# Hybrid block: compressed attention, linear recurrent unit and squared-ReLU MLP

A Trainium2 kernel in Tile, and a series of changes to it. Each change is traced through the code, then its result is given.

The kernel splits most fp32 matmul operands into a `hi` and a `lo` part, and `unit_mm` sums three matmuls per slice (hi·hi, lo·hi, hi·lo) in one PSUM tile. The `MID` string orders the middle part: `k` and `v` build the compression inputs `tc_`, each `c` advances `cmp_units` by one step with one `chi`/`clo` entry from `cconv`, `g` runs a gate unit, and `S` and `T` start the attention lanes. Lanes are generators that `tick()` advances between matmuls, with delayed work in `deferred`. Many low-part subtracts go through `late`, from which `pump(n)` issues all but the newest `n`. Tiles come from tagged pools such as `w` (10 slots), `R` (16) and `tmp` (13); Tile hands out the slots in the order of first writes and places the semaphores.

## The inputs

The reference program's inputs, by name, type and shape:

~~~text
x: float32 [1, 512, 1024]
norm1_w: float32 [1, 1024]
w_in: float32 [1, 1024, 5400]
cmp_pos_k: float32 [1, 32, 64]
cmp_pos_v: float32 [1, 32, 64]
cmp_k_w1: float32 [1, 2048, 256]
cmp_k_w2: float32 [1, 256, 64]
cmp_v_w1: float32 [1, 2048, 256]
cmp_v_w2: float32 [1, 256, 64]
conv_w: float32 [1, 4, 1024]
conv_b: float32 [1, 1024]
lru_w_a: float32 [1, 16, 64, 64]
lru_b_a: float32 [1, 1024]
lru_w_i: float32 [1, 16, 64, 64]
lru_b_i: float32 [1, 1024]
lru_lambda: float32 [1, 1024]
w_up_attn: float32 [1, 512, 1024]
w_up_rnn: float32 [1, 1024, 1024]
w_out: float32 [1, 1024, 1024]
norm2_w: float32 [1, 1024]
mlp_w1: float32 [1, 1024, 4096]
mlp_w2: float32 [1, 4096, 1024]
final_norm_w: float32 [1024]
~~~

## The kernel

This version passes the check below. Parts that the changes do not touch are left out, as marked.

~~~python
from contextlib import ExitStack
import concourse.bass as bass
import concourse.tile as tile
from concourse import mybir
from concourse._compat import with_exitstack
F32 = mybir.dt.float32
F32R = mybir.dt.float32r
BF16 = mybir.dt.bfloat16
NW = 10
AF = mybir.ActivationFunctionType
OP = mybir.AluOpType
AX = mybir.AxisListType
P = 128
S = 512
D = 1024
KD = D // P
NH = 8
NG = 2
DH = 64
NT = S // P
NCB = 32
EPS = 1e-6
ASC = DH ** -0.5
NEG = -1e30
FT = 32
CDF = 1
NTMP = 13
NWARM = 10
DMA_AHEAD = 5
CONV_AHEAD = 2
AV_LAG = 2
PORD = (1, 5, 6, 2, 7, 4, 3)
PLAST = (1, 5, 6, 2, 7, 4, 3)
PW = (1, 5, 6, 2, 7, 4, 3)
UORD = (0, 4, 1, 5, 2, 6, 3, 7)
WLO = "dd" * 14
HSEQ = "0PP1PP2PP3P"
TD = 2
QL = 6
YPOOL = (0,)
ML = 6
HLO = "dd"
ELO = "dd" * 7
LLO = "dd" * 14
PARTS = 2
MID = "kvgccccSTgcccc"
EAHEAD = (0, 0)
HPT = "mm"
HQD = 4
KPD = 3
XSTEP = 2
XN = 3
SCT = "av"
CDEL = 0
GSTEP = (2,) * 13 + (1,) * 3
VEC = {}
_o = 0
for _n, _w in (("n1", 8), ("n2", 8), ("cw", 32), ("cb", 8), ("ba", 8), ("bi", 8), ("lam", 8)):
    VEC[_n] = (_o, _o + _w)
    _o += _w
NVEC = _o
RORDER = [(0, 0)] + [x for c in range(1, 8) for x in ((0, c), (1, c - 1))] + [(1, 7)]
@with_exitstack
def kernel_body(ctx: ExitStack, tc: tile.TileContext, a, out: bass.AP):
    nc = tc.nc
    pe, act, dve, pool, sp = nc.tensor, nc.scalar, nc.vector, nc.gpsimd, nc.sync
    const = ctx.enter_context(tc.tile_pool(name="const", bufs=1))
    ring = ctx.enter_context(tc.tile_pool(name="ring", bufs=1))
    wpool = ctx.enter_context(tc.tile_pool(name="wpool", bufs=3))
    tmp = ctx.enter_context(tc.tile_pool(name="tmp", bufs=NTMP))
    small = ctx.enter_context(tc.tile_pool(name="small", bufs=4))
    psum = ctx.enter_context(tc.tile_pool(name="psum", bufs=2, space=bass.MemoryType.PSUM))
    ctx.enter_context(tc.manual_schedule(engines={nc.tensor.engine, nc.sync.engine}))
    early = tc.manual_schedule(engines={pe.engine, sp.engine, act.engine, dve.engine, pool.engine})
    early.__enter__()
    def f(x):
        return x.bitcast(F32)
    RING = {"X": 16, "A": 8, "B": 8, "R": 16, "T": 8}
    def rt(tag, name, dt=F32):
        return ring.tile([P, S], dt, name=name, tag=tag, bufs=RING[tag])
    def tt(name, shape=None, dt=F32):
        return tmp.tile(shape or [P, S], dt, name=name, tag="tmp")
    def wt(name, dt=F32R):
        return wpool.tile([P, 1024], dt, name=name, tag="w", bufs=NW)
    def pt(tag, name, shape=None):
        return psum.tile(shape or [P, S], F32, name=name, tag=tag)
    def st(name, shape):
        return small.tile(shape, F32, name=name)
    warm = const.tile([P, S], BF16, name="warm")
    dve.memset(warm, 0.0)
    tiny = const.tile([P, 1], F32, name="tiny")
# ... lines 92 to 96 left out
    vec = const.tile([P, NVEC], F32, name="vec")
    sp.dma_start(vec, a["vec"])
    def v(n, c, k=1):
        o = VEC[n][0] + c * k
        return vec[:, o:o + k]
    jobs = []
    hw = set()
    def job(src, n=1024, lo="dd", hi="aa", by="sw"):
        if by == "hw":
            hw.add(len(jobs))
        jobs.append((src, n, lo + hi))
# ... lines 108 to 111 left out
    VK = ((0, 3), (3, 6), (6, 8))
# ... lines 113 to 123 left out
    WHEAD = len(jobs)
# ... lines 125 to 127 left out
    CH = [[2 * n, 2 * n + 1] for n in range(6)] + [[12, 13, 14, 15]]
    NC = len(CH)
    CH = dict(enumerate(CH), w=[100, 101, 102, 103])
# ... lines 131 to 136 left out
    LHEAD = len(jobs) + len(units) - 14
# ... lines 138 to 146 left out
    def load(n):
        src, w, _ = jobs[n]
        if n in hw:
            raws[n] = const.tile([P, 1024], F32, name="vraw", tag="big", bufs=2) if n > 5 else wt("wraw", F32)
            sp.dma_start(raws[n][:, :w], src)
        else:
            raws[n] = wt("whi")
            pool.dma_start(raws[n][:, :w], src)
    def conv(n):
        src, w, _ = jobs[n]
        if n in hw:
            hi, lo = wt("whi"), wt("wlo")
            q = w // 2
            for m in range(2):
                sl = slice(m * q, (m + 1) * q)
                act.copy(hi[:, sl], raws[n][:, sl])
                pump(1, lambda sl=sl: dve.tensor_tensor(
                    lo[:, sl], raws[n][:, sl], f(hi[:, sl]), op=OP.subtract))
            pump(0)
        else:
            hi, lo = raws[n], wt("wlo")
            act.activation(lo[:, :w], f(hi[:, :w]), AF.Copy, scale=-1.0)
            pool.dma_start(lo[:, :w], src, accum_op=OP.add)
        convs[n] = (hi, lo)
        done.add(n)
    done = set()
    def dma_to(i):
        while nxt["dma"] <= min(i, len(jobs) - 1):
# ... lines 175 to 197 left out
            nxt["dma"] += 1
    def split(hi, lo, src, eng="d", he="a"):
        if he == "a":
            act.copy(hi, src)
        else:
            dve.tensor_copy(hi, src)
        (pool if eng == "p" else dve).tensor_tensor(lo, src, f(hi), op=OP.subtract)
# ... lines 205 to 228 left out
    RPOS = {0: [(0, 0)], 1: [(0, 1)], 2: [(1, 1)], 3: [(1, 0)]}
    RW = {0: [(0, 0)], 1: [(0, 1)], 2: [(1, 1), (1, 0)]}
    if PW[1] == 2:
        RW = {0: [(0, 0)], 1: [(1, 0)], 2: [(0, 1), (1, 1)]}
    RLAST = {0: [(0, 0)], 1: [(0, 1)], 2: [(1, 1), (1, 0)]}
    BUSE = {1: (0, 0), 5: (0, 0), 6: (0, 0), 7: (0, 1), 2: (1, 0), 4: (0, 0), 3: (1, 1)}
    PREP = {5: ((0, 0), (0, 1), (0, 0)), 6: ((0, 0), (1, 1), (0, 0)), 7: ((0, 1), (1, 1), (0, 1)),
            4: ((0, 0), (1, 0), (0, 0))}
    AFTER = {1: (5,), 5: (6, 7), 6: (4,)}
    braw = {}
    def p_dma(n, prod, u):
        last = n == NC - 1
        pos = (PW if n == "w" else PLAST if last else PORD).index(prod)
        prs = CH[n][2 * u:2 * u + 2]
        if n == "w":
            if pos == 2 and u == 0:
                for x, y in RW[2][::-1] if RW[2][0] == (1, 1) else RW[2]:
                    for pr in CH[n]:
                        braw[pr, x, y] = rt("R", f"braw{pr}_{x}{y}")
            for x, y in RW.get(pos, ()):
                if pos < 2:
                    r = wt("wraw", F32)
                for m, pr in enumerate(prs):
                    if pos < 2:
                        braw[pr, x, y] = r[:, m * S:(m + 1) * S]
                    sp.dma_start(braw[pr, x, y], a["wo"][pr - 100, x, y])
            return
        for x, y in (RLAST if last else RPOS).get(pos, ()):
            for pr in prs:
                r = rt("R" if last and x else "B", f"braw{pr}_{x}{y}")
                sp.dma_start(r, a["w2"][pr * 2 + x, y])
                braw[pr, x, y] = r
    def p_conv(key, m, hi, lo, eng):
        n, prod, u = key
        pr = CH[n][2 * u + m]
        split(hi, lo, braw[(pr,) + BUSE[prod]], eng)
        for nx in AFTER.get(prod, ()):
            o, i0, i1 = (braw[(pr,) + k] for k in PREP[nx])
            dve.tensor_tensor(o, i0, i1, op=OP.subtract)
    def wnext():
        i = nxt["use"]
        nxt["use"] += 1
        if ahead[0]:
            conv_to(i)
            dma_to(i + ahead[0])
            conv_to(i + ahead[1], PARTS)
        return convs.pop(i) if i in convs else raws[i]
    lanes = []
    late = []
    def pump(n, fn=None):
        if fn:
            late.append(fn)
        while len(late) > n:
            late.pop(0)()
    ahead = list(EAHEAD)
    deferred = []
    step = [3]
    slot = [0]
    def defer(n, fn):
        deferred.append((slot[0] + n, fn))
    def tick():
        slot[0] += 1
        due = [x for x in deferred if x[0] <= slot[0]]
        deferred[:] = [x for x in deferred if x[0] > slot[0]]
        for _, fn in due:
            fn()
        for ln in list(lanes):
            if next(ln, "end") == "end":
                lanes.remove(ln)
    def drain():
        while lanes or deferred:
            tick()
    xT = [None] * KD
    dma_to(3)
    xq = {}
    for i in range(NT):
        for c in range(2):
            xq[i, c] = tt(f"xq{i}{c}")
            sp.dma_start(xq[i, c], a["xt"][i, c])
    posr = const.tile([P, 2, 16], F32, name="posr")
    sp.dma_start(posr, a["pos"])
    craw = []
    def c_load():
        t = const.tile([P, 1024], F32, name=f"craw{len(craw)}", tag="big", bufs=2)
        sp.dma_start(t, a["cw1"][len(craw)])
        craw.append(t)
    ones = const.tile([P, P], F32, name="ones")
    dve.memset(ones, 1.0)
    ident = const.tile([P, P], F32, name="ident")
    pool.affine_select(ident, ones, pattern=[[-1, P]], compare_op=OP.is_equal, fill=0.0,
                       base=0, channel_multiplier=1)
    mhalf = const.tile([P, NT], F32, name="mhalf")
    dve.memset(mhalf, -0.5)
    def ss_pow(ps, nt, name, r):
        ms = st(name + "_ms", [P, nt])
        dve.tensor_tensor(ms, ps[:, :, 0], ps[:, :, 1], op=OP.add)
        dve.tensor_scalar(ms, ms, 1.0 / D, EPS, op0=OP.mult, op1=OP.add)
        pool.tensor_tensor(r, ms, mhalf[:, :nt], op=OP.pow)
        return r
    def ss_bcast(r, nt, name):
        pb = pt("av", name + "_b", [P, nt * P])
        for i in range(nt):
            pe.matmul(pb[:, i * P:(i + 1) * P], lhsT=r[:, i:i + 1].to_broadcast([P, P]), rhs=ident,
                      start=(i == 0), stop=True, skip_group_check=True)
        return pb
    o1 = tt("o1", [P, NT, NCB])
    pool.memset(o1, 1.0)
    m01 = const.tile([P, NT, NCB], F32, name="m01")
    pool.affine_select(m01, o1, pattern=[[P, NT], [-16, NCB]], compare_op=OP.is_ge, fill=0.0,
                       base=-31, channel_multiplier=1)
    mneg = const.tile([P, NT, NCB], F32, name="mneg")
    tri = const.tile([P, P], BF16, name="tri")
    pool.affine_select(tri, warm[:, 0:P], pattern=[[-1, P]], compare_op=OP.is_ge, fill=NEG,
                       base=0, channel_multiplier=1)
    identb = const.tile([P, P], BF16, name="identb")
    uc = const.tile([P, 8], F32, name="uc")
    ac = const.tile([P, 8], F32, name="ac")
    hb = const.tile([P, 16], F32, name="hb")
    def constants():
        dve.tensor_scalar(mneg, m01, 1e30, -1e30, op0=OP.mult, op1=OP.add)
        dve.tensor_copy(identb, ident)
        o = VEC["ba"][0]
        dve.tensor_scalar(hb, vec[:, o:o + 16], 0.5, None, op0=OP.mult)
        lam = vec[:, VEC["lam"][0]:VEC["lam"][1]]
        ez, sv, s2, ser = (st(n, [P, 8]) for n in ("ez", "sv", "s2", "ser"))
        dve.scalar_tensor_tensor(ez, lam, -1.0, lam, op0=OP.mult, op1=OP.max)
        act.activation(ez, ez, AF.Exp, scale=-1.0)
        yield
        dve.tensor_scalar(sv, ez, 2.0, None, op0=OP.add)
        dve.reciprocal(sv, sv)
        dve.tensor_tensor(sv, ez, sv, op=OP.mult)
        dve.tensor_tensor(s2, sv, sv, op=OP.mult)
        yield
        dve.tensor_scalar(ser, s2, 1.0 / 17, None, op0=OP.mult)
        for n in (15, 13, 11, 9, 7, 5, 3):
            dve.scalar_tensor_tensor(ser, ser, 1.0 / n, s2, op0=OP.add, op1=OP.mult)
# ... lines 365 to 369 left out
        dve.scalar_tensor_tensor(ser, ser, 2.0, s2, op0=OP.mult, op1=OP.add)
        dve.tensor_scalar(uc, ser, 2.0, None, op0=OP.mult)
        dve.tensor_scalar(ac, ser, -4.0, None, op0=OP.mult)
    sel = const.tile([P, DH], F32, name="sel")
    pool.tensor_tensor(sel, ident[:, 0:DH], ident[:, DH:P], op=OP.add)
    consts = constants()
    ssq1 = const.tile([P, NT, 2], F32, name="ssq1")
    qps = [pt("mm", "q0"), pt("mm", "q1"), pt("s", "q2"), pt("s", "q3")]
    rb = const.tile([P, S], F32, name="rb")
    xwh, xwl, wq = [], [], []
    for k in range(KD):
        if k % 2 == 0:
            raw = raws[k // 2]
            wh2 = wt("whi")
            wl2 = wt("wlo")
            nxt["use"] += 1
            nxt["conv"] += 1
        hs = slice((k % 2) * S, (k % 2 + 1) * S)
        xh = rt("R", f"xwh{k}", F32R)
        xl = rt("R", f"xwl{k}", F32R)
        act.copy(wh2[:, hs], raw[:, hs])
        act.activation(xh, xT[k], AF.Identity, scale=v("n1", k))
        dve.tensor_tensor(wl2[:, hs], raw[:, hs], f(wh2[:, hs]), op=OP.subtract)
        dve.scalar_tensor_tensor(xl, xT[k], v("n1", k), f(xh), op0=OP.mult, op1=OP.subtract)
        xwh.append(xh)
        xwl.append(xl)
        wq.append((wh2[:, hs], wl2[:, hs]))
        next(consts, None)
    for i in range(NT):
        for c in range(2):
            act.activation(xq[i, c], xq[i, c], AF.Square, accum_out=ssq1[:, i, c:c + 1])
    rc = const.tile([P, NT], F32, name="rc")
    rch = const.tile([P, NT], F32, name="rch")
    for k in range(KD):
        for t in range(3):
            for j in range(4):
                cs = slice(j * P, (j + 1) * P)
                l_, r_ = ((wq[k][0], xwh[k]), (wq[k][1], xwh[k]), (wq[k][0], xwl[k]))[t]
                pe.matmul(qps[j], lhsT=l_[:, cs], rhs=r_, start=(k == 0 and t == 0),
                          stop=(k == KD - 1 and t == 2))
        if k == 5:
            conv(4)
            rs_ = ss_pow(ssq1, NT, "n1", rc)
            dve.tensor_scalar(rch, rc, 0.5, None, op0=OP.mult)
        if k == 5:
            conv(5)
        if k == 6:
            rb_ps = ss_bcast(rs_, NT, "n1")
            act.copy(rb, rb_ps)
            conv(6)
            conv(7)
            load(9)
            load(8)
            c_load()
        if k == 1:
            load(4)
            load(5)
            load(6)
            load(7)
    nxt["use"], nxt["conv"] = 4, max(4, nxt["conv"])
    xnh, xnl = [], []
    for k in range(KD):
        xnh.append(rt("X", f"xnh{k}", F32R))
        xnl.append(rt("X", f"xnl{k}", F32R))
    def xn_part(k0, k1):
        for k in range(k0, k1):
            x32 = tt("x32")
            dve.scalar_tensor_tensor(x32, xT[k], v("n1", k), rb, op0=OP.mult, op1=OP.mult)
            act.copy(xnh[k], x32)
            pump(1, lambda k=k, x32=x32: dve.tensor_tensor(xnl[k], x32, f(xnh[k]), op=OP.subtract))
    qs = [rt("A", f"qs{h}", F32R) for h in range(NH)]
    def q_evac(j):
        q32 = tt("q32")
        dve.tensor_tensor(q32, qps[j], rb, op=OP.mult)
        e, o = qs[2 * j], qs[2 * j + 1]
        act.copy(e[0:64], q32[0:64])
        act.copy(o[64:128], q32[64:128])
        def lo():
            dve.tensor_tensor(e[64:128], q32[0:64], f(e[0:64]), op=OP.subtract)
            dve.tensor_tensor(o[0:64], q32[64:128], f(o[64:128]), op=OP.subtract)
        pump(1, lo)
    def unit_mm(ps, w, ah, al, ks, first=True, last=True, sl=slice(0, S), o=0, ticks=True):
        wh, wl = w
        n = len(ks)
        for i, k in enumerate(ks):
            c = slice(o + i * P, o + (i + 1) * P)
            pe.matmul(ps, lhsT=wh[:, c], rhs=ah[k][:, sl], start=(first and i == 0), stop=False)
            pe.matmul(ps, lhsT=wl[:, c], rhs=ah[k][:, sl], start=False, stop=False)
            pe.matmul(ps, lhsT=wh[:, c], rhs=al[k][:, sl], start=False, stop=(last and i == n - 1))
            if ticks and i % step[0] == step[0] - 1 and i < n - 1:
                tick()
    def full_unit(ah, al, name, evac, tag="mm"):
        w = wnext()
        ps = pt(tag, name)
        unit_mm(ps, w, ah, al, range(KD))
        evac(ps)
        tick()
    def z_unit(name, evac, tag="mm"):
        full_unit(xnh, xnl, name, evac, tag)
    def xw_unit(name, evac, tag):
        full_unit(xwh, xwl, name, evac, tag)
    kh, kl = {}, {}
    def k_evac(ps, br):
        k32 = tt("k32")
        dve.tensor_tensor(k32, ps, rb, op=OP.mult)
        for g in range(NG):
            rs, ro = slice(g * 64, g * 64 + 64), slice(64 - g * 64, 128 - g * 64)
            h = rt("B", f"kh{br}{g}", F32R)
            l = rt("B", f"kl{br}{g}", F32R)
            act.copy(h[rs], k32[rs])
            kh[br, g], kl[br, g] = h, l
        def lo():
            for g in range(NG):
                rs, ro = slice(g * 64, g * 64 + 64), slice(64 - g * 64, 128 - g * 64)
                h, l = kh[br, g], kl[br, g]
                dve.tensor_tensor(l[rs], k32[rs], f(h[rs]), op=OP.subtract)
                act.copy(h[ro], k32[rs])
                act.copy(l[ro], f(l[rs]))
        pump(1, lo)
    for j in range(4):
        q_evac(j)
    conv(9)
    load(10)
    xn_part(0, 4)
    xw_unit("k0", lambda ps: k_evac(ps, 0), "t")
    xn_part(4, 6)
    conv(8)
    c_load()
    load(11)
    conv(10)
    xn_part(6, 8)
    xw_unit("k1", lambda ps: k_evac(ps, 1), "t")
    pump(0)
    conv(11)
    vs = [const.tile([P, 2, NG, P], F32R, name=f"vs{i}", tag="vs", bufs=NT) for i in range(NT)]
    gt = const.tile([P, NT, 24], F32, name="gt")
    vps = [pt("mm", "v0"), pt("mm", "v1"), pt("s", "v2"), pt("s", "v3")]
    for k0, k1 in VK:
        wh, wl = wnext()
        for k in range(k0, k1):
            ws = slice((k - k0) * 280, (k - k0 + 1) * 280)
            for i in range(NT):
                isl = slice(i * P, (i + 1) * P)
                o_ = vps[i][:, :280]
                pe.matmul(o_, lhsT=xwh[k][:, isl], rhs=wh[:, ws], start=(k == 0), stop=False)
                pe.matmul(o_, lhsT=xwh[k][:, isl], rhs=wl[:, ws], start=False, stop=False)
                pe.matmul(o_, lhsT=xwl[k][:, isl], rhs=wh[:, ws], start=False, stop=(k == KD - 1))
        tick()
    for i in (2, 3, 0, 1):
        pv = vps[i][:, 0:256].rearrange("p (b g d) -> p b g d", b=2, g=NG)
        act.activation(vs[i][:, :, :, 0:64], pv, AF.Copy, scale=rc[:, i:i + 1])
        act.activation(gt[:, i, :], vps[i][:, 256:280], AF.Tanh, scale=rch[:, i:i + 1])
        for b in range(2):
            dve.scalar_tensor_tensor(vs[i][:, b, :, 64:128], pv[:, b], rc[:, i:i + 1], f(vs[i][:, b, :, 0:64]),
                                     op0=OP.mult, op1=OP.subtract)
        dve.tensor_scalar(gt[:, i, :], gt[:, i, :], 0.5, 0.5, op0=OP.mult, op1=OP.add)
    cw2k = const.tile([P, 2, P], F32, name="cw2k")
    sp.dma_start(cw2k, a["cw2k"])
    cw2v = const.tile([P, 2, DH], F32, name="cw2v")
    sp.dma_start(cw2v, a["cw2v"])
    kcd = const.tile([P, NG, 2, NCB], F32R, name="kcd")
    vcs = const.tile([2 * NCB, NG, P], F32R, name="vcs")
    ready = {}
    def gelu_t(x, t):
        act.activation(t, x, AF.Square)
        dve.tensor_scalar(t, t, 0.044715, 1.0, op0=OP.mult, op1=OP.add)
        dve.tensor_tensor(t, t, x, op=OP.mult)
        act.activation(t, t, AF.Tanh, scale=0.7978845608028654)
    def big(name, shape, dt=F32):
        return const.tile(shape, dt, name=name, tag="big", bufs=2)
    tc_ = {}
    def t_evac(ps, w):
        for m in range(2):
            if m and not w:
                conv(12)
            T = tt("T", [P, 8, NG, NCB])
            for g in range(NG):
                dve.tensor_copy(T[:, :, g, NCB - 1], posr[:, w, m * 8:m * 8 + 8])
            for g in range(NG):
                pv = ps[g * 64:g * 64 + 64].rearrange("p (n s) -> p n s", s=16)
                for hf in range(2):
                    o_ = T[hf * 64:hf * 64 + 64, :, g, 0:NCB - 1].rearrange("p j n -> p n j")
                    act.copy(o_, pv[:, m:m + NCB - 1, hf::2])
            for c in (2 * m, 2 * m + 1):
                t = ring.tile([P, 4, 2, DH], F32R, name=f"tc{c}", tag="T", bufs=8)
                src = T[:, (c % 2) * 4:(c % 2) * 4 + 4].rearrange("p j g n -> p j (g n)")
                act.copy(t[:, :, 0], src)
                pump(1, lambda t=t, src=src: dve.tensor_tensor(t[:, :, 1], src, f(t[:, :, 0]), op=OP.subtract))
                tc_[w, c] = t
    def cmp_finish(hp, w):
        hs = tt("hs", [P, 2 * P])
        act.copy(hs, hp)
        for _ in range(HQD):
            yield
        hq = pt("t", "hq", [P, 2, NG, NCB])
        for hf in range(2):
            pe.matmul(hq[:, hf].rearrange("p g n -> p (g n)"), lhsT=hs[:, hf * P:hf * P + P], rhs=sel,
                      start=(hf == 0), stop=True, skip_group_check=True)
        hx = tt("hx", [P, 2, NG, NCB])
        t1 = tt("ht1", [P, 2, NG, NCB])
        act.copy(t1, hq)
        for hf in range(2):
            dve.tensor_scalar(hx[:, hf], t1[:, hf], t1[:, hf, 0, NCB - 1:NCB], None, op0=OP.add)
        yield
        act.activation(t1, hx, AF.Square)
        dve.tensor_scalar(t1, t1, 0.044715, 1.0, op0=OP.mult, op1=OP.add)
        dve.tensor_tensor(t1, t1, hx, op=OP.mult)
        yield
        act.activation(t1, t1, AF.Tanh, scale=0.7978845608028654)
        dve.tensor_scalar(t1, t1, 0.5, 0.5, op0=OP.mult, op1=OP.add)
        dve.tensor_tensor(hx, hx, t1, op=OP.mult)
        for _ in range(KPD):
            yield
        if w == 0:
            kp = pt("t", "kp", [P, NG * NCB])
            for hf in range(2):
                pe.matmul(kp, lhsT=cw2k[:, hf, :], rhs=hx[:, hf].rearrange("p g n -> p (g n)"),
                          start=(hf == 0), stop=(hf == 1))
            kpv = kp.rearrange("p (g n) -> p g n", g=NG)
            act.copy(kcd[:, :, 0], kpv)
            dve.tensor_tensor(kcd[:, :, 1], kpv, f(kcd[:, :, 0]), op=OP.subtract)
        else:
            vp = pt("t", "vp", [NCB, NG, DH])
            for g in range(NG):
                for hf in range(2):
                    pe.matmul(vp[:, g, :], lhsT=hx[:, hf, g, :], rhs=cw2v[:, hf, :],
                              start=(g == 0 and hf == 0), stop=(hf == 1), skip_group_check=True)
            for m in range(2):
                rs = slice(m * NCB, (m + 1) * NCB)
                act.copy(vcs[rs, :, 0:64], vp)
                dve.tensor_tensor(vcs[rs, :, 64:128], vp, f(vcs[0:NCB, :, 0:64]), op=OP.subtract)
        yield
        ready["c", w] = True
    def cmp_units():
        for w in range(2):
            hp = pt(HPT, f"hid{w}", [P, 2 * P])
            for c in range(4):
                ws = cconv.pop(0)
                for jj in range(4):
                    for m in range(2):
                        pe.matmul(hp, lhsT=tc_[w, c][:, jj].rearrange("p l n -> p (l n)"),
                                  rhs=ws[m][:, jj * 256:jj * 256 + 256],
                                  start=(c == 0 and jj == 0 and m == 0), stop=(c == 3 and jj == 3 and m == 1))
                if c == 3:
                    lanes.append(cmp_finish(hp, w))
                yield
    ath = [rt("T", f"ath{k}", F32R) for k in range(4)]
    atl = [rt("T", f"atl{k}", F32R) for k in range(4)]
    def av_evac(av, g, i):
        up = tt("up", [64, S])
        act.copy(up, av[64:128])
        a32 = tt("a32", [P, 2, P])
        avv = av[0:64].rearrange("p (j e t) -> p j e t", j=2, e=2)
        upv = up.rearrange("p (j e t) -> p j e t", j=2, e=2)
        for e in range(2):
            dve.tensor_tensor(a32[e * 64:(e + 1) * 64], avv[:, :, e, :], upv[:, :, e, :], op=OP.add)
        def fin():
            for j in range(2):
                c = g * 2 + j
                cs = slice(i * P, (i + 1) * P)
                act.copy(ath[c][:, cs], a32[:, j, :])
                dve.tensor_tensor(atl[c][:, cs], a32[:, j, :], f(ath[c][:, cs]), op=OP.subtract)
        defer(1, fin)
    pcs = {}
    def cmp_probs(i):
        while ("c", 0) not in ready:
            yield
        for _ in range(CDEL):
            yield
        sc = pt(SCT, "sc", [P, NH, 2, NCB])
        for h in range(NH):
            g = h // 4
            pe.matmul(sc[:, h], lhsT=qs[h][:, i * P:(i + 1) * P], rhs=kcd[:, g],
                      start=(h == 0), stop=True, skip_group_check=True)
        pc = small.tile([P, NH, NCB], F32, name="pc", bufs=1)
# ... lines 645 to 664 left out
    def s_lane():
        for n, (i, g, br) in enumerate(items):
            nk = (i + 1) * P
            hpb = min(4, S // nk)
            while n - len([x for x in ready if x[0] == "tr"]) > 1:
                yield
            mx = st("mx", [P, 4])
            nb = st("nb", [P, 4])
            sm = st("sm", [P, 4])
            heads = []
            per = S // nk if i < 2 else 1
            if i >= 2 and n % 2:
                store = [big("pr", [P, 2, 512]) for _ in range(2)]
                heads = [store[r // 2][:, r % 2, 0:nk] for r in range(4)]
            else:
                store = [tt("pr", [P, per, nk]) for _ in range(4 // per)]
                heads = [store[r // per][:, r % per, :] for r in range(4)]
            for h0 in range(0, 4, hpb):
                sb = pt("s", "sb", [P, hpb, nk])
                for r in range(hpb):
                    h = g * 4 + h0 + r
                    q_ = qs[h][:, i * P:(i + 1) * P]
                    pe.matmul(sb[:, r, :], lhsT=q_, rhs=kh[br, g][:, 0:nk], start=(r == 0), stop=False,
                              skip_group_check=True)
                    pe.matmul(sb[:, r, :], lhsT=q_, rhs=kl[br, g][:, 0:nk], start=False, stop=False,
                              skip_group_check=True)
                pe.matmul(sb[:, :, i * P:nk], lhsT=identb, rhs=tri[:, None, :].to_broadcast([P, hpb, P]),
                          start=False, stop=True, skip_group_check=True)
                hsl = slice(h0, h0 + hpb)
                dve.tensor_reduce(mx[:, hsl], sb, op=OP.max, axis=AX.X)
                dve.tensor_scalar(nb[:, hsl], mx[:, hsl], -ASC, None, op0=OP.mult)
                def exps(h0=h0, sb=sb, heads=heads, nb=nb, sm=sm, hpb=hpb):
                    for r in range(hpb):
                        c = slice(h0 + r, h0 + r + 1)
                        act.activation(heads[h0 + r], sb[:, r, :], AF.Exp, bias=nb[:, c], scale=ASC,
                                       accum_out=sm[:, c])
                defer(1, exps)
                last = h0 + hpb == 4
                if last:
                    def fin(n=n, i=i, g=g, br=br, sm=sm, heads=heads):
                        rr = st("rr", [P, 4])
                        dve.tensor_scalar(rr, sm, 1e-20, None, op0=OP.max)
                        dve.reciprocal(rr, rr)
                        dve.tensor_tensor(rr, rr, gt[:, i, g * 12 + br + 1:g * 12 + br + 11:3], op=OP.mult)
                        for r in range(4):
                            dve.tensor_scalar(heads[r], heads[r], rr[:, r:r + 1], None, op0=OP.mult)
                        probs[n] = heads
                    defer(2, fin)
                yield
        ready["s", 0] = True
    def tr_step(src, rows, w_, av, first, last, fin=None):
        tp = pt("t", "tp", [rows, 4, P])
        for r in range(4):
# ... lines 718 to 729 left out
        def mm():
            for m, t in enumerate(parts):
                pe.matmul(av, lhsT=w_, rhs=t, start=(first and m == 0), stop=(last and m == len(parts) - 1))
            if fin:
                fin()
        defer(AV_LAG, mm)
    def tr_lane():
        for n, (i, g, br) in enumerate(items):
            while n not in probs:
                yield
            for _ in range(1 if n else TD):
                yield
            if br == 0:
                av = pt("av", "av")
            if g == 0 and br == 0:
                lanes.append(cmp_probs(i))
            heads = probs.pop(n)
            for kb in range(i + 1):
                tr_step(lambda r: heads[r][:, kb * P:(kb + 1) * P], P, vs[kb][:, br, g, :], av,
                        br == 0 and kb == 0, False)
                if kb == i:
                    ready["tr", n] = True
                yield
            if br == 1:
                while i not in pcs or ("c", 1) not in ready:
                    yield
                tr_step(lambda r: pcs[i][:, g * 4 + r, :], NCB, vcs[:, g, :], av, False, True,
                        lambda av=av, g=g, i=i: av_evac(av, g, i))
                yield
    tga, tgb = [], []
    def gate_evac(n, ps):
        t = rt("R", f"tg{n}")
        act.activation(t, ps, AF.Tanh, scale=0.5)
        (tga if n < 8 else tgb).append(t)
    cconv = []
    def c_split():
        n = c_split.n
        if n == 8:
            return
        c_split.n += 1
        hi, lo = wt("chi"), wt("clo")
        for m in range(2):
            sl = slice(m * S, (m + 1) * S)
            act.copy(hi[:, sl], craw[n][:, sl])
            pump(1, lambda sl=sl: dve.tensor_tensor(lo[:, sl], craw[n][:, sl], f(hi[:, sl]), op=OP.subtract))
        cconv.append((hi, lo))
        if len(craw) < 8:
            c_load()
    c_split.n = 0
    cmp = cmp_units()
    ng = 0
    extra = {"k": lambda: (load(12), c_split()), "v": c_split, "g": c_split}
    for x in MID + "g" * (16 - MID.count("g")):
        if ng < 1 and x in extra:
            extra[x]()
        if x == "c":
            if not cconv:
                c_split()
            pump(0)
            next(cmp)
            c_split()
            if len(craw) > 5 and 13 not in raws:
                load(13)
            if len(craw) > 6 and 13 not in done:
                conv(13)
            tick()
        elif x == "T":
            pump(0)
            early.__exit__(None, None, None)
            ahead[:] = DMA_AHEAD, CONV_AHEAD
            lanes.append(tr_lane())
        elif x == "S":
            lanes.append(s_lane())
        elif x == "k":
            z_unit("kc", lambda ps: t_evac(ps, 0), "av")
        elif x == "v":
            z_unit("vc", lambda ps: t_evac(ps, 1), "av")
        else:
            step[0] = GSTEP[ng]
            z_unit(f"g{ng}", lambda ps, n=ng: gate_evac(n, ps))
            ng += 1
    while ("s", 0) not in ready:
        tick()
    ahead[:] = DMA_AHEAD, CONV_AHEAD
    step[0] = XSTEP
    xc, gg = {}, {}
    def xr_evac(c, ps):
        x = rt("A", f"xc{c}")
        act.activation(x, ps, AF.Identity, scale=v("cw", c * 4 + 3), bias=v("cb", c))
        for sft in (1, 2, 3):
            dve.scalar_tensor_tensor(x[:, sft:], ps[:, :S - sft], v("cw", c * 4 + 3 - sft), x[:, sft:],
                                     op0=OP.mult, op1=OP.add)
        xc[c] = x
    def gr_evac(c, ps):
        x = rt("B", f"gr{c}")
        act.copy(x, ps)
        t = tt("gt1")
        act.activation(t, x, AF.Square)
        dve.tensor_scalar(t, t, 0.044715, 1.0, op0=OP.mult, op1=OP.add)
        def g1():
            dve.tensor_tensor(t, t, x, op=OP.mult)
            act.activation(t, t, AF.Tanh, scale=0.7978845608028654)
        def g2():
            dve.scalar_tensor_tensor(x, t, 1.0, x, op0=OP.add, op1=OP.mult)
            gg[c] = x
# ... lines 835 to 837 left out
    def lru_lane():
        while ("tr", len(items) - 1) not in ready:
            yield
        for c in range(KD):
# ... lines 842 to 860 left out
            else:
                ti = const.tile([P, S], F32, name=f"lti{c}", tag="vs", bufs=NT)
# ... lines 863 to 869 left out
            def p1(c=c, tr=tr, ti=ti):
                dve.scalar_tensor_tensor(xc[c], ti, 1.0, xc[c], op0=OP.add, op1=OP.mult)
                act.activation(ti, tr, AF.Exp, scale=ac[:, c:c + 1], bias=ac[:, c:c + 1])
                act.activation(tr, tr, AF.Tanh, scale=uc[:, c:c + 1], bias=uc[:, c:c + 1])
            def p2(c=c, tr=tr, ti=ti):
                dve.tensor_scalar(tr, tr, 1e-30, None, op0=OP.max)
                dve.scalar_tensor_tensor(xc[c], ti, 1.0, xc[c], op0=OP.add, op1=OP.mult)
                lru[c] = (ti, tr)
# ... lines 878 to 886 left out
    def rn_split(c):
        rnh[c] = rt("X", f"rnh{c}", F32R)
        rnl[c] = rt("X", f"rnl{c}", F32R)
        act.activation(rnh[c], rn[c], AF.Copy, scale=0.25)
        dve.scalar_tensor_tensor(rnl[c], rn[c], 0.25, f(rnh[c]), op0=OP.mult, op1=OP.subtract)
    def scan_lane(cs):
# ... lines 893 to 896 left out
        for c in cs:
# ... lines 898 to 904 left out
            yield
    lanes.append(lru_lane())
    for n, (kind, c) in enumerate(RORDER):
        if n == XN:
            step[0] = 3
        if kind:
            z_unit(f"gr{c}", lambda ps: gr_evac(c, ps))
        else:
            z_unit(f"xr{c}", lambda ps: xr_evac(c, ps))
    def rn_lane():
        for c in range(4):
            rn_split(c)
            yield
    lanes.append(rn_lane())
    for n in range(4):
        w = wnext()
        for jj in range(2):
            j = n * 2 + jj
            ps = pt(("mm", "t")[j % 2], f"ua{j}")
            unit_mm(ps, w, ath, atl, range(4), o=jj * 512)
            dve.scalar_tensor_tensor(tga[j], tga[j], 1.0, ps, op0=OP.add, op1=OP.mult)
            tick()
    drain()
    hp_, hf32 = {}, {}
    def combos(p, x, h, tags=("X", "X", "A")):
        e, q = hp_, hf32
        if x == 0:
            t = const.tile([P, S], F32R, name=f"ha{p}", tag="vs", bufs=NT)
            split(t[:, 0:256], t[:, 256:512], h[:, 0:256])
            sb = tt("sb")
            dve.tensor_tensor(sb[:, 0:256], h[:, 0:256], h[:, 256:512], op=OP.subtract)
            q[p] = (h, sb)
            e[p, 1] = (t[:, 0:256], t[:, 256:512])
            return
        h0, sb = q.pop(p)
        hh, hl = rt(tags[0], f"hh{p}", F32R), rt(tags[0], f"hl{p}", F32R)
        split(hh, hl, h)
        e[p, 2] = (hh[:, 0:256], hl[:, 0:256])
        e[p, 4] = (hh[:, 256:512], hl[:, 256:512])
        sa = tt("sa")
        dve.tensor_tensor(sa[:, 0:256], h0[:, 256:512], h[:, 256:512], op=OP.add)
        dve.tensor_tensor(sa[:, 256:512], sa[:, 0:256], h0[:, 0:256], op=OP.subtract)
        dve.tensor_tensor(sb[:, 256:512], h[:, 0:256], sa[:, 256:512], op=OP.subtract)
        def fin():
            for t, tag, pr in ((sa, tags[1], (5, 6)), (sb, tags[2], (7, 3))):
                sh, sl = rt(tag, f"sh{p}", F32R), rt(tag, f"sl{p}", F32R)
                split(sh, sl, t)
                for m in range(2):
                    ms = slice(m * 256, (m + 1) * 256)
                    e[p, pr[m]] = (sh[:, ms], sl[:, ms])
        if CDF:
            defer(CDF, fin)
        else:
            fin()
    def ur_evac(j, ps):
        dve.scalar_tensor_tensor(tgb[j], tgb[j], 1.0, ps, op0=OP.add, op1=OP.mult)
        dve.tensor_tensor(tga[j], tga[j], tgb[j], op=OP.add)
        combos(100 + j % 4, j // 4, tga[j], ("A", "B", "X"))
    for j in UORD:
        full_unit(rnh, rnl, f"ur{j}", lambda ps: ur_evac(j, ps))
    x2 = [[None] * 2 for _ in range(NT)]
    for i in range(NT):
        for c in range(2):
            x2[i][c] = rt("T", f"x2_{i}{c}")
    for c in range(2):
        for i in range(NT):
            sp.dma_start(x2[i][c], a["xt"][i, c])
    fwb = [big(f"fwb{c}", [P, S]) for c in range(2)]
    for c in range(2):
        sp.dma_start(fwb[c], a["fw"][c:c + 1, :].to_broadcast([P, S]))
    ssq = const.tile([P, NT, 2], F32, name="ssq")
    r2 = const.tile([P, NT], F32, name="r2")
    hnh = [rt("R", f"hnh{j}", F32R) for j in range(KD)]
    hnl = [rt("R", f"hnl{j}", F32R) for j in range(KD)]
    def sumsq(i, c):
        junk = tt("junk")
        act.activation(junk, x2[i][c], AF.Square, accum_out=ssq[:, i, c:c + 1])
    def hn_lane(c, tags):
        for jj in range(4):
            j = c * 4 + jj
            tp = pt(tags[jj % len(tags)], f"xt{j}")
            for i in range(NT):
                pe.transpose(tp[:, i * P:(i + 1) * P], x2[i][c][:, jj * P:(jj + 1) * P], ident)
            act.activation(hnh[j], tp, AF.Identity, scale=v("n2", j))
            dve.scalar_tensor_tensor(hnl[j], tp, v("n2", j), f(hnh[j]), op0=OP.mult, op1=OP.subtract)
            yield
    def norm2():
        ms = st("n2_ms", [P, NT])
        dve.tensor_tensor(ms, ssq[:, :, 0], ssq[:, :, 1], op=OP.add)
        dve.tensor_scalar(ms, ms, 1.0 / D, EPS, op0=OP.mult, op1=OP.add)
        dve.reciprocal(r2, ms)
    bank = {}
    PTAG = {1: "s", 6: "s", 7: "s", 5: "t", 3: "t", 2: "av", 4: "av"}
    ADDS = {1: ((0, 0),), 6: ((0, 1),), 7: ((1, 0), (1, 1)), 5: ((1, 1),), 3: ((0, 1),), 2: ((0, 0),), 4: ((1, 0),)}
    LASTADD = {n: {y: p for p in o for y in ADDS[p]} for n, o in (("w", PW), (NC - 1, PLAST))}
# ... lines 1000 to 1019 left out
    def p_unit(n, prod, u):
        w = wnext()
        for q in range(2):
            p_mm(n, prod, u, q, w)
    def p_last(n, prod):
        ws = [wnext(), wnext()]
        for q in range(2):
            for u in range(2):
                p_mm(n, prod, u, q, ws[u])
    def h_evac(b, ps):
        h = tt("h32")
        act.activation(h, ps, AF.Relu)
        dve.tensor_tensor(h, h, h, op=OP.mult)
        combos(b // 2, b % 2, h)
    def h_unit(b):
        full_unit(hnh, hnl, f"h{b}", lambda ps: h_evac(b, ps))
    fins, pend = {}, []
    def flush():
        while pend:
            pend.pop(0)()
# ... lines 1040 to 1060 left out
        def fin():
            y0, y1 = rt("R", f"y{i}0"), rt("R", f"y{i}1")
            if i in YPOOL:
                pool.tensor_tensor(y0, xf, rs.to_broadcast([P, S]), op=OP.mult)
            else:
                act.activation(y0, xf, AF.Copy, scale=rs)
            dve.scalar_tensor_tensor(y1, x2[i][c], rs, fwb[c], op0=OP.mult, op1=OP.mult)
            for cc, y in ((c, y1), (c0, y0)) if i in YPOOL else ((c0, y0), (c, y1)):
                sp.dma_start(out[i, cc], y)
# ... lines 1070 to 1099 left out
def kernel(**inputs):
# ... lines 1101 to 1106 left out
    def cols(x):
        return x.reshape(-1, P).T
    def tiles(w):
        k, m = w.shape
        return np.ascontiguousarray(
            w.reshape(k // P, P, m // P, P).transpose(2, 1, 0, 3).reshape(m // P, P, k))
# ... lines 1113 to 1153 left out
    for n, x in arr.items():
        x = np.ascontiguousarray(x)
        arrays[f"in_{n}_dram"] = x
        aps[n] = nc.dram_tensor(f"in_{n}_dram", x.shape, _mybir.dt.from_np(x.dtype), kind="ExternalInput").ap()
    o = nc.dram_tensor("out_0_dram", (NT, 2, P, S), F32, kind="ExternalOutput").ap()
# ... lines 1159 to 1164 left out
~~~

## The check

Each version is built for the chip and then run in the instruction-level simulator with its race detector on. The run must end, and the outputs must be finite and agree with the reference within bounds. A version can fail by a data race (a PSUM bank conflict among them), a semaphore race, a deadlock, NaN or inf, wrong values, a read of memory that it has not written, or a refusal by the build. The simulator fills memory that was never written with NaN and refuses most reads of bytes that still belong to an earlier tile. Tile gives a tile its slot at its first write; tiles of one tag take their slots in the order in which the code first writes them, while other ready work may be reordered; a deadlock over slots is found when the kernel is built.

## Change 1, to the kernel above

~~~diff
--- before.py
+++ after.py
@@ -309,8 +309,14 @@
     sp.dma_start(posr, a["pos"])
     craw = []
     def c_load():
-        t = const.tile([P, 1024], F32, name=f"craw{len(craw)}", tag="big", bufs=2)
-        sp.dma_start(t, a["cw1"][len(craw)])
+        n = len(craw)
+        if n < 4 or n > 5:
+            t = [tt(f"craw{n}{m}") for m in range(2)]
+        else:
+            t = const.tile([P, 1024], F32, name=f"craw{n}", tag="big", bufs=2)
+            t = [t[:, 0:S], t[:, S:]]
+        for m in range(2):
+            sp.dma_start(t[m], a["cw1"][n][:, m * S:(m + 1) * S])
         craw.append(t)
     ones = const.tile([P, P], F32, name="ones")
     dve.memset(ones, 1.0)
@@ -377,6 +383,7 @@
     qps = [pt("mm", "q0"), pt("mm", "q1"), pt("s", "q2"), pt("s", "q3")]
     rb = const.tile([P, S], F32, name="rb")
     xwh, xwl, wq = [], [], []
+    next(consts)
     for k in range(KD):
         if k % 2 == 0:
             raw = raws[k // 2]
@@ -387,14 +394,15 @@
         hs = slice((k % 2) * S, (k % 2 + 1) * S)
         xh = rt("R", f"xwh{k}", F32R)
         xl = rt("R", f"xwl{k}", F32R)
-        act.copy(wh2[:, hs], raw[:, hs])
+        (act.copy if k else dve.tensor_copy)(wh2[:, hs], raw[:, hs])
         act.activation(xh, xT[k], AF.Identity, scale=v("n1", k))
         dve.tensor_tensor(wl2[:, hs], raw[:, hs], f(wh2[:, hs]), op=OP.subtract)
         dve.scalar_tensor_tensor(xl, xT[k], v("n1", k), f(xh), op0=OP.mult, op1=OP.subtract)
         xwh.append(xh)
         xwl.append(xl)
         wq.append((wh2[:, hs], wl2[:, hs]))
-        next(consts, None)
+        if k:
+            next(consts, None)
     for i in range(NT):
         for c in range(2):
             act.activation(xq[i, c], xq[i, c], AF.Square, accum_out=ssq1[:, i, c:c + 1])
@@ -420,7 +428,6 @@
             conv(7)
             load(9)
             load(8)
-            c_load()
         if k == 1:
             load(4)
             load(5)
@@ -494,12 +501,14 @@
     xw_unit("k0", lambda ps: k_evac(ps, 0), "t")
     xn_part(4, 6)
     conv(8)
-    c_load()
+    for _ in range(6):
+        c_load()
     load(11)
     conv(10)
     xn_part(6, 8)
     xw_unit("k1", lambda ps: k_evac(ps, 1), "t")
     pump(0)
+    load(12)
     conv(11)
     vs = [const.tile([P, 2, NG, P], F32R, name=f"vs{i}", tag="vs", bufs=NT) for i in range(NT)]
     gt = const.tile([P, NT, 24], F32, name="gt")
@@ -538,27 +547,26 @@
     def big(name, shape, dt=F32):
         return const.tile(shape, dt, name=name, tag="big", bufs=2)
     tc_ = {}
-    def t_evac(ps, w):
+    def t_evac(ps, w, mid=None):
+        T = [tt(f"T{m}", [P, 8, NG, NCB]) for m in range(2)]
         for m in range(2):
-            if m and not w:
-                conv(12)
-            T = tt("T", [P, 8, NG, NCB])
             for g in range(NG):
-                dve.tensor_copy(T[:, :, g, NCB - 1], posr[:, w, m * 8:m * 8 + 8])
-            for g in range(NG):
-                pv = ps[g * 64:g * 64 + 64].rearrange("p (n s) -> p n s", s=16)
-                for hf in range(2):
-                    o_ = T[hf * 64:hf * 64 + 64, :, g, 0:NCB - 1].rearrange("p j n -> p n j")
-                    act.copy(o_, pv[:, m:m + NCB - 1, hf::2])
-            for c in (2 * m, 2 * m + 1):
-                t = ring.tile([P, 4, 2, DH], F32R, name=f"tc{c}", tag="T", bufs=8)
-                src = T[:, (c % 2) * 4:(c % 2) * 4 + 4].rearrange("p j g n -> p j (g n)")
-                act.copy(t[:, :, 0], src)
-                pump(1, lambda t=t, src=src: dve.tensor_tensor(t[:, :, 1], src, f(t[:, :, 0]), op=OP.subtract))
-                tc_[w, c] = t
-    def cmp_finish(hp, w):
-        hs = tt("hs", [P, 2 * P])
-        act.copy(hs, hp)
+                dve.tensor_copy(T[m][:, :, g, NCB - 1], posr[:, w, m * 8:m * 8 + 8])
+        for g in range(NG):
+            pv = ps[g * 64:g * 64 + 64].rearrange("p (n s) -> p n s", s=16)
+            for hf in range(2):
+                for m in range(2):
+                    o_ = T[m][hf * 64:hf * 64 + 64, :, g, 0:NCB - 1].rearrange("p j n -> p n j")
+                    (act.copy if w else dve.tensor_copy)(o_, pv[:, m:m + NCB - 1, hf::2])
+        if mid:
+            mid()
+        for c in range(4):
+            t = ring.tile([P, 4, 2, DH], F32R, name=f"tc{c}", tag="T", bufs=8)
+            src = T[c // 2][:, (c % 2) * 4:(c % 2) * 4 + 4].rearrange("p j g n -> p j (g n)")
+            act.copy(t[:, :, 0], src)
+            pump(1, lambda t=t, src=src: dve.tensor_tensor(t[:, :, 1], src, f(t[:, :, 0]), op=OP.subtract))
+            tc_[w, c] = t
+    def cmp_finish(hs, w):
         for _ in range(HQD):
             yield
         hq = pt("t", "hq", [P, 2, NG, NCB])
@@ -608,10 +616,12 @@
                 for jj in range(4):
                     for m in range(2):
                         pe.matmul(hp, lhsT=tc_[w, c][:, jj].rearrange("p l n -> p (l n)"),
-                                  rhs=ws[m][:, jj * 256:jj * 256 + 256],
+                                  rhs=ws[m][jj // 2][:, jj % 2 * 256:jj % 2 * 256 + 256],
                                   start=(c == 0 and jj == 0 and m == 0), stop=(c == 3 and jj == 3 and m == 1))
                 if c == 3:
-                    lanes.append(cmp_finish(hp, w))
+                    hs = tt("hs", [P, 2 * P])
+                    act.copy(hs, hp)
+                    lanes.append(cmp_finish(hs, w))
                 yield
     ath = [rt("T", f"ath{k}", F32R) for k in range(4)]
     atl = [rt("T", f"atl{k}", F32R) for k in range(4)]
@@ -767,18 +777,21 @@
         if n == 8:
             return
         c_split.n += 1
-        hi, lo = wt("chi"), wt("clo")
+        if n in (0, 1, 6, 7):
+            hi, lo = ([rt("R", f"{x}{n}{m}", F32R) for m in range(2)] for x in ("chi", "clo"))
+        else:
+            hi, lo = ([t[:, 0:S], t[:, S:]] for t in (wt("chi"), wt("clo")))
         for m in range(2):
-            sl = slice(m * S, (m + 1) * S)
-            act.copy(hi[:, sl], craw[n][:, sl])
-            pump(1, lambda sl=sl: dve.tensor_tensor(lo[:, sl], craw[n][:, sl], f(hi[:, sl]), op=OP.subtract))
+            act.copy(hi[m], craw[n][m])
+            pump(1, lambda m=m: dve.tensor_tensor(lo[m], craw[n][m], f(hi[m]), op=OP.subtract))
         cconv.append((hi, lo))
-        if len(craw) < 8:
+        if n in (1, 2):
             c_load()
     c_split.n = 0
     cmp = cmp_units()
+    CSEQ = ['4', '5l', '', '67v']
     ng = 0
-    extra = {"k": lambda: (load(12), c_split()), "v": c_split, "g": c_split}
+    extra = {"k": lambda: (c_split(), conv(12)), "v": lambda: 0, "g": lambda: 0}
     for x in MID + "g" * (16 - MID.count("g")):
         if ng < 1 and x in extra:
             extra[x]()
~~~

The change splits `craw` into halves held mostly in `tmp`, puts some `chi`/`clo` pairs in ring `R`, loads six `craw` early, and reorders `t_evac`, `constants` and the `hs` copy. Two things are to be checked: whether the `tmp` and `R` slots taken by `craw` and `chi`/`clo` free without a circular wait, and whether `cmp_units` indexes each half in step with the `tc_` tile it multiplies.

At the six `c_load()` calls, `craw` 0 to 3 take eight of 13 `tmp` slots and 4 and 5 take `big`. The `x32`, `k32` or `T` tiles that follow add two at a time, so ten is the peak until the lanes start. `craw` 6 and 7 are loaded after splits 1 and 2, before any lane tile, and their splits need only `R`, so lanes may wait on them but not the reverse. In `R`, the `VK` matmuls have freed the `xwh` and `xwl` tiles. Splits 0 and 1 with `tg0` make nine of 16; splits 6 and 7 with two gate tiles make ten. The eighth `c` stands before `g2`, so all 16 gate tiles then fit. In `w`, the earlier `load(12)` waits at most for `k0`, `k1` and the `VK` units, whose `conv` calls stand before it.

A half is 512 columns, so `jj` = 0 to 3 maps to half `jj // 2` at offset 0 or 256, the columns of `jj * 256`. `cconv` is first in, first out, so step (`w`, `c`) pops split 4`w`+`c`. `tc_[w, c]` comes from `T[c // 2]`, rows `(c % 2) * 4` on. `pump(0)` stands before each `next(cmp)`, so both `lo` halves are issued.

Verdict: it passes the check.

Result: the version passed the check.

## Change 2, to the kernel above

~~~diff
--- before.py
+++ after.py
@@ -31,6 +31,7 @@
 AV_LAG = 2
 PORD = (1, 5, 6, 2, 7, 4, 3)
 PLAST = (1, 5, 6, 2, 7, 4, 3)
+SDVE = (15, 103)
 PW = (1, 5, 6, 2, 7, 4, 3)
 UORD = (0, 4, 1, 5, 2, 6, 3, 7)
 WLO = "dd" * 14
@@ -264,7 +265,7 @@
         split(hi, lo, braw[(pr,) + BUSE[prod]], eng)
         for nx in AFTER.get(prod, ()):
             o, i0, i1 = (braw[(pr,) + k] for k in PREP[nx])
-            dve.tensor_tensor(o, i0, i1, op=OP.subtract)
+            pool.tensor_tensor(o, i0, i1, op=OP.subtract)
     def wnext():
         i = nxt["use"]
         nxt["use"] += 1
@@ -785,7 +786,6 @@
         if x == "c":
             if not cconv:
                 c_split()
-            pump(0)
             next(cmp)
             c_split()
             if len(craw) > 5 and 13 not in raws:
@@ -932,7 +932,7 @@
             t = const.tile([P, S], F32R, name=f"ha{p}", tag="vs", bufs=NT)
             split(t[:, 0:256], t[:, 256:512], h[:, 0:256])
             sb = tt("sb")
-            dve.tensor_tensor(sb[:, 0:256], h[:, 0:256], h[:, 256:512], op=OP.subtract)
+            pool.tensor_tensor(sb[:, 0:256], h[:, 0:256], h[:, 256:512], op=OP.subtract)
             q[p] = (h, sb)
             e[p, 1] = (t[:, 0:256], t[:, 256:512])
             return
@@ -942,9 +942,10 @@
         e[p, 2] = (hh[:, 0:256], hl[:, 0:256])
         e[p, 4] = (hh[:, 256:512], hl[:, 256:512])
         sa = tt("sa")
-        dve.tensor_tensor(sa[:, 0:256], h0[:, 256:512], h[:, 256:512], op=OP.add)
-        dve.tensor_tensor(sa[:, 256:512], sa[:, 0:256], h0[:, 0:256], op=OP.subtract)
-        dve.tensor_tensor(sb[:, 256:512], h[:, 0:256], sa[:, 256:512], op=OP.subtract)
+        en = dve if p in SDVE else pool
+        en.tensor_tensor(sa[:, 0:256], h0[:, 256:512], h[:, 256:512], op=OP.add)
+        en.tensor_tensor(sa[:, 256:512], sa[:, 0:256], h0[:, 0:256], op=OP.subtract)
+        en.tensor_tensor(sb[:, 256:512], h[:, 0:256], sa[:, 256:512], op=OP.subtract)
         def fin():
             for t, tag, pr in ((sa, tags[1], (5, 6)), (sb, tags[2], (7, 3))):
                 sh, sl = rt(tag, f"sh{p}", F32R), rt(tag, f"sl{p}", F32R)
~~~

The change moves the subtracts in `p_conv` and most sums in `combos` from `dve` to `pool`, and drops the `pump(0)` before `next(cmp)`. Two things are to be checked: whether `pool` reaches each moved operation without waiting on a slot that this operation must free, and whether both `lo` halves of each `cconv` entry are written before the matmul in `cmp_units` that reads them.

The subtract in `p_conv` overwrites one of its own inputs, a `braw` tile that already has its slot: every `PREP` entry names its output again as the second input. In `combos`, `sb` and `sa` are two of the four `tmp` tiles of a pair, beside two `h32`, out of 13. All these tiles lie in SBUF, and each moved line keeps its place in the code behind the lines that fill its operands. No moved operation waits for a slot that it must free.

`c_split` issues its first `lo` half and leaves the second in `late` through `pump(1, ...)`. Splits 0 to 2 run at `k`, `v` and `g`, splits 3 to 6 at the first four `c` steps, and the `pump(0)` at `T` issues what is left of them. Split 7 runs at the fifth `c`. At the sixth and seventh, `c_split()` returns at `if n == 8:`, and `tick()` serves `deferred`, not `late`.

The eighth `c` pops entry 7 and multiplies by `ws[1]`, columns 512 on. That half of `clo` is unwritten and still holds an earlier `w` tile's bytes.

Verdict: it reads memory that it has not written, or goes out of bounds.

Result: the version read memory that it had not written, or went out of bounds.

~~~text
RuntimeError: Attempt to read data for sbuf tensor clo_1064 (id: 218) accessed memory that's potentially conflicting with
  - chi_942 (line 85, id: 196)
~~~

## Change 3, on top of change 1

~~~diff
--- before.py
+++ after.py
@@ -383,7 +383,6 @@
     qps = [pt("mm", "q0"), pt("mm", "q1"), pt("s", "q2"), pt("s", "q3")]
     rb = const.tile([P, S], F32, name="rb")
     xwh, xwl, wq = [], [], []
-    next(consts)
     for k in range(KD):
         if k % 2 == 0:
             raw = raws[k // 2]
@@ -800,11 +799,13 @@
                 c_split()
             pump(0)
             next(cmp)
-            c_split()
-            if len(craw) > 5 and 13 not in raws:
-                load(13)
-            if len(craw) > 6 and 13 not in done:
-                conv(13)
+            for y in CSEQ.pop(0) if CSEQ else "":
+                if y == "l":
+                    load(13)
+                elif y == "v":
+                    conv(13)
+                else:
+                    c_split()
             tick()
         elif x == "T":
             pump(0)
@@ -814,9 +815,9 @@
         elif x == "S":
             lanes.append(s_lane())
         elif x == "k":
-            z_unit("kc", lambda ps: t_evac(ps, 0), "av")
+            z_unit("kc", lambda ps: t_evac(ps, 0, lambda: (c_split(), c_split())), "av")
         elif x == "v":
-            z_unit("vc", lambda ps: t_evac(ps, 1), "av")
+            z_unit("vc", lambda ps: t_evac(ps, 1, lambda: (c_split(), pump(0))), "av")
         else:
             step[0] = GSTEP[ng]
             z_unit(f"g{ng}", lambda ps, n=ng: gate_evac(n, ps))
~~~

The change issues `c_split`, `load(13)` and `conv(13)` from `CSEQ` and from the `mid` callbacks of `t_evac`, and drops the early `next(consts)`. Two things are to be checked: whether the new first-write order of tags `w`, `R` and `tmp` lets every tile get a slot without a circular wait, and whether each `cconv.pop(0)` finds its entry with both `lo` halves already issued.

Tag `w` has ten slots. At `k`, jobs 9 to 12 hold eight. Splits 2 and 3, in the `mid` callbacks, take the two left and job 9's two, which `kc` has read. Splits 4 and 5 take those of jobs 10 and 11, read by `vc` and `g0`. `load(13)` then waits for the third `c`, whose matmuls read split 2 and `tc_`, both issued, and need nothing from `pool`. `conv(13)` takes split 2's other slot. In `R`, splits 0 and 1 with `tg0` make nine of 16, and splits 6 and 7 with `tg0` make nine again after the first two `c` steps. In `tmp`, eight `craw` halves and two `T` make ten of 13; `craw` 6 and 7 come only after splits 1 and 2. Every wait falls on work that holds its slots.

Entries 0 to 3 are appended before the first `c`. `CSEQ` adds 4, then 5, none, then 6 and 7, so the eight pops find 4, 4, 4, 3, 4, 3, 2 and 1 entries. `pump(0)` stands before each `next(cmp)` and empties `late`.

Verdict: it passes the check.

Result: the version passed the check.

## Change 4, to the kernel above

~~~diff
--- before.py
+++ after.py
@@ -31,6 +31,7 @@
 AV_LAG = 2
 PORD = (1, 5, 6, 2, 7, 4, 3)
 PLAST = (1, 5, 6, 2, 7, 4, 3)
+SDVE = (15, 103)
 PW = (1, 5, 6, 2, 7, 4, 3)
 UORD = (0, 4, 1, 5, 2, 6, 3, 7)
 WLO = "dd" * 14
@@ -52,7 +53,7 @@
 XN = 3
 SCT = "av"
 CDEL = 0
-GSTEP = (2,) * 13 + (1,) * 3
+GSTEP = (2,) * 16
 VEC = {}
 _o = 0
 for _n, _w in (("n1", 8), ("n2", 8), ("cw", 32), ("cb", 8), ("ba", 8), ("bi", 8), ("lam", 8)):
@@ -264,7 +265,7 @@
         split(hi, lo, braw[(pr,) + BUSE[prod]], eng)
         for nx in AFTER.get(prod, ()):
             o, i0, i1 = (braw[(pr,) + k] for k in PREP[nx])
-            dve.tensor_tensor(o, i0, i1, op=OP.subtract)
+            pool.tensor_tensor(o, i0, i1, op=OP.subtract)
     def wnext():
         i = nxt["use"]
         nxt["use"] += 1
@@ -932,7 +933,7 @@
             t = const.tile([P, S], F32R, name=f"ha{p}", tag="vs", bufs=NT)
             split(t[:, 0:256], t[:, 256:512], h[:, 0:256])
             sb = tt("sb")
-            dve.tensor_tensor(sb[:, 0:256], h[:, 0:256], h[:, 256:512], op=OP.subtract)
+            pool.tensor_tensor(sb[:, 0:256], h[:, 0:256], h[:, 256:512], op=OP.subtract)
             q[p] = (h, sb)
             e[p, 1] = (t[:, 0:256], t[:, 256:512])
             return
@@ -942,9 +943,10 @@
         e[p, 2] = (hh[:, 0:256], hl[:, 0:256])
         e[p, 4] = (hh[:, 256:512], hl[:, 256:512])
         sa = tt("sa")
-        dve.tensor_tensor(sa[:, 0:256], h0[:, 256:512], h[:, 256:512], op=OP.add)
-        dve.tensor_tensor(sa[:, 256:512], sa[:, 0:256], h0[:, 0:256], op=OP.subtract)
-        dve.tensor_tensor(sb[:, 256:512], h[:, 0:256], sa[:, 256:512], op=OP.subtract)
+        en = dve if p in SDVE else pool
+        en.tensor_tensor(sa[:, 0:256], h0[:, 256:512], h[:, 256:512], op=OP.add)
+        en.tensor_tensor(sa[:, 256:512], sa[:, 0:256], h0[:, 0:256], op=OP.subtract)
+        en.tensor_tensor(sb[:, 256:512], h[:, 0:256], sa[:, 256:512], op=OP.subtract)
         def fin():
             for t, tag, pr in ((sa, tags[1], (5, 6)), (sb, tags[2], (7, 3))):
                 sh, sl = rt(tag, f"sh{p}", F32R), rt(tag, f"sl{p}", F32R)
~~~

The change sets every `GSTEP` entry to 2 and moves the subtracts of `p_conv` and most sums of `combos` from `dve` to `pool`. Two things are to be checked: whether `pool`, which also issues weight DMAs in order, reaches each moved operation without a circular wait over slots, and whether the lanes, ticked less often in the last gate units, still take and free their slots in a workable order.

The moved lines touch only SBUF tiles: `braw`, `h32` or `tga[j]`, `sb`, `sa`. The Trainium skill's PSUM page says that GpSimd cannot touch PSUM, and none of these tiles lies there. The `p_conv` subtract overwrites a `braw` tile that has its slot; `sb` and `sa` are two of a pair's four `tmp` tiles out of 13. Ten `w` slots are five jobs of `hi` and `lo`; where the moved operations stand, the DMA for job i+5 waits in the worst case for unit i. `wnext` calls `conv_to(i)` before `dma_to(i + ahead[0])`, and the sums that unit i reads come from earlier evacuations. What unit i needs stands ahead of that DMA.

Gate units 13 to 15 now give four ticks, not eight. `while ("s", 0) not in ready:` supplies the rest before `xc` or `gr` takes a slot of `qs`, `kh` or `kl`. The test `> 1` in `s_lane` leaves at most two items untransposed. They are one `br` pair with `g` = 1, which needs `pcs[i]`, so each `cmp_probs` was opened earlier. The xr and gr units then give 51 ticks before `ath` is read.

Verdict: it passes the check.

Result: the version passed the check.

## Change 5, on top of change 4

~~~diff
--- before.py
+++ after.py
@@ -491,17 +491,16 @@
         q_evac(j)
     conv(9)
     load(10)
-    xn_part(0, 4)
+    xn_part(0, 3)
+    conv(10)
     xw_unit("k0", lambda ps: k_evac(ps, 0), "t")
-    xn_part(4, 6)
     conv(8)
     c_load()
     load(11)
-    conv(10)
-    xn_part(6, 8)
+    xn_part(3, 8)
+    conv(11)
+    pump(0)
     xw_unit("k1", lambda ps: k_evac(ps, 1), "t")
-    pump(0)
-    conv(11)
     vs = [const.tile([P, 2, NG, P], F32R, name=f"vs{i}", tag="vs", bufs=NT) for i in range(NT)]
     gt = const.tile([P, NT, 24], F32, name="gt")
     vps = [pt("mm", "v0"), pt("mm", "v1"), pt("s", "v2"), pt("s", "v3")]
@@ -539,24 +538,29 @@
     def big(name, shape, dt=F32):
         return const.tile(shape, dt, name=name, tag="big", bufs=2)
     tc_ = {}
+    tg_ = {}
     def t_evac(ps, w):
-        for m in range(2):
-            if m and not w:
-                conv(12)
-            T = tt("T", [P, 8, NG, NCB])
+        for c in range(4):
+            t = ring.tile([P, 4, 2, DH], F32R, name=f"tc{c}", tag="T", bufs=8)
+            tv = t.rearrange("p j l (g n) -> p l g j n", g=NG)
             for g in range(NG):
-                dve.tensor_copy(T[:, :, g, NCB - 1], posr[:, w, m * 8:m * 8 + 8])
+                act.copy(tv[:, 0, g, :, NCB - 1], posr[:, w, c * 4:c * 4 + 4])
+                dve.tensor_tensor(tv[:, 1, g, :, NCB - 1], posr[:, w, c * 4:c * 4 + 4],
+                                  f(tv[:, 0, g, :, NCB - 1]), op=OP.subtract)
+            tc_[w, c] = t
+            tg_[w, c] = tv
+        def part(c):
+            m, s0 = c // 2, (c % 2) * 8
             for g in range(NG):
                 pv = ps[g * 64:g * 64 + 64].rearrange("p (n s) -> p n s", s=16)
                 for hf in range(2):
-                    o_ = T[hf * 64:hf * 64 + 64, :, g, 0:NCB - 1].rearrange("p j n -> p n j")
-                    act.copy(o_, pv[:, m:m + NCB - 1, hf::2])
-            for c in (2 * m, 2 * m + 1):
-                t = ring.tile([P, 4, 2, DH], F32R, name=f"tc{c}", tag="T", bufs=8)
-                src = T[:, (c % 2) * 4:(c % 2) * 4 + 4].rearrange("p j g n -> p j (g n)")
-                act.copy(t[:, :, 0], src)
-                pump(1, lambda t=t, src=src: dve.tensor_tensor(t[:, :, 1], src, f(t[:, :, 0]), op=OP.subtract))
-                tc_[w, c] = t
+                    hs = slice(hf * 64, hf * 64 + 64)
+                    src = pv[:, m:m + NCB - 1, s0 + hf:s0 + hf + 7:2]
+                    h, l = (tg_[w, c][hs, x, g, :, 0:NCB - 1].rearrange("p j n -> p n j") for x in range(2))
+                    act.copy(h, src)
+                    pump(2, lambda l=l, h=h, src=src: dve.tensor_tensor(l, src, f(h), op=OP.subtract))
+        for c in range(4):
+            part(c)
     def cmp_finish(hp, w):
         hs = tt("hs", [P, 2 * P])
         act.copy(hs, hp)
@@ -784,9 +788,6 @@
         if ng < 1 and x in extra:
             extra[x]()
         if x == "c":
-            if not cconv:
-                c_split()
-            pump(0)
             next(cmp)
             c_split()
             if len(craw) > 5 and 13 not in raws:
~~~

The change reorders `conv`, `xn_part` and `pump(0)` around the `k0` and `k1` units, has `t_evac` write `tc_` straight from PSUM, and drops `conv(12)` there and the guard and `pump(0)` before `next(cmp)`. Two things are to be checked: whether `late` issues every `tc_` and `clo` subtract before its matmul, and whether the new order of tag `w` tiles leaves no circular wait.

`part` pushes four subtracts per `c`, and `pump(2, ...)` leaves two in `late` after each `t_evac`. The `c_split()` at `v` pushes out those of `kc`, and the one at the first `g` those of `vc`, so every `tc_` low part is issued before the first `c`. Splits 3 to 7 follow at the first five `c` steps. The `pump(0)` at `T` clears splits up to 6. Split 7 comes after `T` and leaves its subtract for `lo[:, 512:1024]` in `late`. At the later `c` steps `c_split()` returns at `if n == 8:`, and `tick()` serves `deferred`.

For tag `w`, jobs 4 to 11 need 16 `hi` and `lo` tiles against ten slots. The missing six are those of jobs 4, 5 and 6, freed by `k0`, `k1` and the first `VK` unit on `pe`. Of tag `w`, these units need only the tiles of `conv(4)` to `conv(6)`, written earlier, so no circle closes.

The eighth `c`, with `w` = 1 and `c` = 3, multiplies by columns 512 on of split 7's `clo`. They are unwritten and still hold an earlier `w` tile's bytes.

Verdict: it reads memory that it has not written, or goes out of bounds.

Result: the version read memory that it had not written, or went out of bounds.

~~~text
RuntimeError: Attempt to read data for sbuf tensor clo_1116 (id: 214) accessed memory that's potentially conflicting with
  - chi_991 (line 85, id: 191)
~~~
